# State-space and convolution layer with a routed mixture-of-experts feed-forward block

A Trainium2 kernel in raw Bass, and a series of changes to it. Each change is traced through the code, then its result is given.

The kernel projects 264 tokens through strips of weights held in a four-slot ring, runs a gated convolution and a diagonal state-space recurrence, normalises, and then sends the tokens through 64 routed experts and a shared one. The expert part goes in visits of two experts: PE multiplies gathered rows by `gu` weights into PSUM bank 0, ACT and DVE form the gated product, PE applies the `dn` weights into banks 4 and 5, and the next visit's `combine` scatters the result back by tokens. DVE adds the eight combined chunks into `acc`, while PE turns the rows and selects the indices for coming visits. SP refills the weight slots, and Pool gathers the rows by index. All engines run their own streams and are ordered only by counted semaphores such as `gu_done`, `hx_ready`, `combined`, `added` and `y_split`.

## The inputs

The reference program's inputs, by name, type and shape:

~~~text
x_prompt: float32 [1, 256, 1024]
x_sample: float32 [8, 1, 1024]
state_conv: float32 [1, 8, 2, 1024]
state_ssm_re: float32 [1, 8, 64, 64]
state_ssm_im: float32 [1, 8, 64, 64]
w_in: float32 [1, 1024, 6144]
b_in: float32 [1, 6144]
conv_w: float32 [1, 3, 1024]
w_conv_out: float32 [1, 1024, 1024]
a_re: float32 [1, 64, 64]
a_im: float32 [1, 64, 64]
log_dt: float32 [1, 64]
ssm_b_re: float32 [1, 64, 64, 16]
ssm_b_im: float32 [1, 64, 64, 16]
ssm_c_re: float32 [1, 64, 16, 64]
ssm_c_im: float32 [1, 64, 16, 64]
ssm_d: float32 [1, 1024]
w_glu: float32 [1, 1024, 1024]
b_glu: float32 [1, 1024]
w_ssm_out: float32 [1, 1024, 1024]
w_o: float32 [1, 1024, 1024]
ln1_g: float32 [1, 1024]
ln1_b: float32 [1, 1024]
w_router: float32 [1, 1024, 64]
router_bias: float32 [1, 64]
w_gate: float32 [1, 64, 1024, 256]
w_up: float32 [1, 64, 1024, 256]
w_down: float32 [1, 64, 256, 1024]
ws_gate: float32 [1, 1024, 256]
ws_up: float32 [1, 1024, 256]
ws_down: float32 [1, 256, 1024]
ln2_g: float32 [1, 1024]
ln2_b: float32 [1, 1024]
~~~

## The kernel

This version passes the check below. Parts that the changes do not touch are left out, as marked.

~~~python
from contextlib import ExitStack
import numpy as np
import concourse.bass as bass
from concourse import mybir
ALU = mybir.AluOpType
ACT = mybir.ActivationFunctionType
AX = mybir.AxisListType
F32 = mybir.dt.float32
I32 = mybir.dt.int32
BF16 = mybir.dt.bfloat16
F32R = mybir.dt.float32r
P = 128
D = 1024
KC = D // P
LP = 256
NS = 8
T = LP + NS
G, H, N = 64, 16, 64
NT = G * N // P
PB = P // 32
SEG = 64
NSEG = LP // SEG
SS = NS // NSEG
ROW = SEG + SS
HC = KC // 2
E = 64
F = 256
FC = F // P
TOPK, RG, TOPG = 8, 8, 4
EG = E // RG
ROUTED_SCALE = 2.5
EPS = 1e-5
ALPHA = 2.0 ** 0.25
TC = 3
US, CG, XC, BG, GA, GB, CONV, GLU, SSM, OUT = (i * KC for i in range(10))
STRIPS = 10 * KC
RING = 4
UNIT = 2
UNITS = NT // UNIT
TURN_AT = 6
X_FROM = CG + 4
Y_FIRST = 6
Y_AFTER = {51: (0, Y_FIRST), 55: (Y_FIRST, KC)}
GELU_AFTER = [52, 52, 53, 53, 54, 54, 55, 55]
X_PARTS = 4
V_BIN = 0
V_BGLU = V_BIN + 6 * KC
V_CW = V_BGLU + KC
V_D = V_CW + 3 * KC
V_LN = V_D + KC
V_ARE = V_LN + 4 * KC
V_AIM = V_ARE + NT
V_LDT = V_AIM + NT
V_RB = V_LDT + NT
NV = V_RB + E
EXP_C = [1.0 / 5040, 1.0 / 720, 1.0 / 120, 1.0 / 24, 1.0 / 6, 0.5, 1.0, 1.0]
LN2_HI, LN2_LO = 0.693359375, -2.12194440e-4
PI2_A, PI2_B, PI2_C = 6.28125, 1.9350051879882812e-03, 3.0199159819567e-07
MAGIC = 12582912.0
GONE = -1e30
class Steps:
    def __init__(self, eng, sem):
        self.eng, self.sem, self.n = eng, sem, 0
    def did(self, ins):
        ins.then_inc(self.sem, 1)
        self.n += 1
        return self.n
    def settle(self):
        self.eng.wait_ge(self.sem, self.n)
def build(nc, x_t, w_front, vecs, b_sm, c_sm, h0, conv_state, w_router, w_gu, w_dn,
          o_y, o_conv_p, o_conv_s, o_ssm_p, o_ssm_s):
    with ExitStack() as ctx:
        def sb(name, shape, dt=F32):
            return ctx.enter_context(nc.sbuf_tensor(name, shape, dt))
        def sem(name):
            return ctx.enter_context(nc.semaphore(name))
        def carve(flat, *shapes):
            at, out = 0, []
            for shape in shapes:
                n = int(np.prod(shape))
                names = "abcd"[:len(shape)]
                v = flat[:, at:at + n].rearrange(f"p ({' '.join(names)}) -> p {' '.join(names)}", **{m: k for m, k in zip(names, shape)})
                out.append(v)
                at += n
            assert at <= flat.shape[1], (at, flat.shape)
            return out
        SL = 64
        SLOTS = 4
        PAIRS = E // 2
        BIG = float(1 << 20)
        GU_BANK = 0
        SUM_BANKS = (1, 7, 4, 5)
        SUMS = len(SUM_BANKS)
        MEAN_BANK, SQUARE_BANK = (4, 2), (5, 6)
        SHARED_BANKS = (7, 4, 5, 1)
        TOTAL_BANK = 3
        LAST_BANKS = (3, 6, 1, 7, 0, 5, 4, 3)
        vec = sb("vec", [P, NV])
        ident = sb("ident", [P, P])
        ones = sb("ones", [P, P])
        tri = sb("tri", [P, P])
        tri16 = sb("tri16", [P, P], BF16)
# ... lines 103 to 138 left out
        SLOT_PAIRS = ((4, 5), (0, 1), (2, 3))
        DOWN_PAIRS = ((4, 5), (0, 1), (2, 3), (7, 5), (0, 1), (2, 3))
# ... lines 141 to 145 left out
        S, = carve(s_flat.bitcast(BF16), (2, TC, 2 * SL))
        pk, = carve(pk_flat.bitcast(BF16), (TC, E))
        wr_g = y_flat[:, D:D + KC * E].rearrange("p (k e) -> p k e", k=KC)
        HT = T - P
# ... lines 150 to 155 left out
        POOL_SQUARES = 4
        strip_sums, weight_sum = (sml[:].rearrange("p a t -> p (a t)")[:, a:b] for a, b in ((0, KC * KC), (2 * NT, 2 * NT + KC)))
        tok = [P, P, NS]
        x_dram = nc.dram_tensor("x_rows_dram", [T, D], F32, kind="Internal").ap()
# ... lines 160 to 162 left out
        psum = ctx.enter_context(nc.psum_tensor("banks", [P, 8, 512], F32))
        X_BANKS = (psum[:, 0:2], psum[:, 2:4], psum[:, 4:6])
# ... lines 165 to 228 left out
        lists_ready = sem("lists_ready")
        iotas_ready = sem("iotas_ready")
        gathers_cleared = sem("gathers_cleared")
        shared_gu = sem("shared_gu")
        shared_mid = sem("shared_gu_first_halves")
        shared_silu = sem("shared_silu")
        shared_h = sem("shared_h")
        shared_dn = sem("shared_dn")
        shared_used = sem("shared_used")
        gu_in = [sem(f"gu_slot{i}_loaded") for i in range(6)]
        dn_in = [sem(f"dn_slot{i}_loaded") for i in range(8)]
        dve_idx = sem("dve_idx")
        shifted = sem("positions_shifted")
        select_ready = sem("select_ready")
        selected = sem("selected")
        idx_ready = sem("idx_ready")
        gathered = [sem(f"gathered{i}") for i in range(2)]
        turned = sem("turned")
        xg_ready = sem("xg_ready")
        gu_done = sem("gu_done")
        silu_done = sem("silu_done")
        hx_ready = sem("hx_ready")
        dn_done = sem("dn_done")
        gain_ready = sem("gain_ready")
        first_term = sem("first_term_ready")
        y_split = sem("y_split")
        last_dn = sem("last_dn_half_done")
        last_rows = sem("last_rows_ready")
        channels_summed = sem("channels_summed")
# ... lines 258 to 271 left out
        def over_segments(table, k):
            return table[:, UNIT * k:UNIT * k + UNIT].rearrange("p (o t) s -> p o t s", o=1).broadcast_to([P, NSEG, UNIT, SEG])
        def by_segments(ap):
            return ap.rearrange("p t (g s) -> p g t s", s=SEG)
        def half_prod(k, i):
            return (prod, prod_odd)[k // 2 % 2][:, k % 2, i].rearrange("p (g t s) -> p g t s", t=UNIT, s=SEG)
        def sine_product(c, u, r):
            return prod[:, c % 2, 2 * u + r].rearrange("p (g t s) -> p g t s", t=UNIT, s=SEG)
        def prompt_part(r, k):
            return xt[:, r, :, UNIT * k:UNIT * k + UNIT, 0:SEG]
        def samples(ap):
            return ap.rearrange("p t (g i) -> p g t i", i=SS)
        def strip_count(n):
            return 16 * (n // RING + (0 if n % RING < 2 else 1))
        with nc.Block() as block:
            PER_TURN = 6
            TURNS = (PAIRS - 2) // PER_TURN
            MORE = (6, 5, 5, 6)
            MOST = TURNS + sum(MORE)
            assert 2 + PER_TURN * TURNS == PAIRS and len(MORE) == T // SL
            def n_turns(eng):
                eng.wait_ge(lists_ready, 1)
                return eng.value_load(rounds[0:1, 0:1], min_val=TURNS, max_val=MOST)
            QUARTERS = 4
            SHARED_AT = (None, (0, 1), (2,), (3,), (4,), (5,), (6, 7))
            @block.sync
            def _(sp):
# ... lines 299 to 304 left out
                for h in range(2):
                    sp.dma_start(ring[:, 1, HC * h:HC * h + HC], w_front[1, :, P * HC * h:P * HC * (h + 1)]).then_inc(second_strip[h], 16)
                sp.dma_start(ring[:, 2], w_front[2]).then_inc(slot_loaded[2], 16)
                sp.dma_start(b_in_sm, b_sm).then_inc(s_b, 16)
                sp.dma_start(ring[:, 3], w_front[3]).then_inc(slot_loaded[3], 16)
                sp.dma_start(h0s, h0).then_inc(s_h0, 16)
                sp.dma_start(cst[:], conv_state).then_inc(s_cst, 16)
                sp.dma_start(cS, c_sm).then_inc(s_c, 16)
                def load_gu(s, w, halves=range(2)):
                    for h in halves:
                        sp.dma_start(gu[s][:, HC * h:HC * h + HC], w[:, HC * 2 * F * h:HC * 2 * F * (h + 1)]).then_inc(gu_in[s], 16)
                parts = [("gu", 2, 0), ("dn", 2, 0), ("gu", 3, 1), ("dn", 3, 1), ("gu", 0, 4), ("dn", 4, 2), ("gu", 4, 2), ("dn", 5, 3), ("gu", E, 3), ("dn", E, 6)]
                pieces = [(kind, e, s, h) for kind, e, s in parts for h in range(2 if kind == "gu" else 1)]
                for n in range(RING, STRIPS):
                    sp.wait_ge(strips_done, n - RING + 1)
                    if n - RING >= OUT:
                        sp.wait_ge(weights_summed, n - RING - OUT + 1)
                    sp.dma_start(ring[:, n % RING], w_front[n]).then_inc(slot_loaded[n % RING], 16)
                    if n == CONV + RING:
                        sp.wait_ge(u_ready, 1)
# ... lines 325 to 342 left out
                sp.wait_ge(weights_summed, KC)
                load_gu(5, w_gu[1])
                sp.dma_start(dn[4], w_dn[0]).then_inc(dn_in[4], 16)
                sp.wait_ge(stat_out, 2)
# ... lines 347 to 349 left out
                for c in range(TC):
                    sp.wait_ge(xrow_ready, c + 1)
                    sp.dma_start(x_dram[c * P:c * P + tok[c]], xrow[c][0:tok[c]]).then_inc(rows_stored, 16)
                sp.wait_ge(shared_mid, 1)
                sp.wait_ge(gathered[0], 16)
                load_gu(3, w_gu[5], [0])
                sp.wait_ge(shared_gu, 2 * FC)
                load_gu(3, w_gu[5], [1])
                def refill(it, slots, downs, experts):
                    sp.wait_ge(gu_done, it + 1)
                    for s, e in zip(slots, experts):
                        sp.dma_start(gu[s], w_gu[bass.ds(e, 1)].rearrange("o p f -> (o p) f")).then_inc(gu_in[s], 16)
                    sp.wait_ge(dn_done, it + 1)
                    for s, e in zip(downs, experts):
                        if s is not None:
                            sp.dma_start(dn[s], w_dn[bass.ds(e, 1)].rearrange("o p f -> (o p) f")).then_inc(dn_in[s], 16)
                sp.wait_ge(lists_ready, 1)
                refills = sp.value_load(rounds[0:1, 1:2], min_val=TURNS - 1, max_val=MOST - 1)
                for it in range(5):
                    refill(it, SLOT_PAIRS[it % 3], DOWN_PAIRS[(it + 3) % 6] if it else (None, 5), [2 * it + 6, 2 * it + 7])
                with sp.Fori(0, refills) as q:
                    for k in range(5, 5 + PER_TURN):
                        refill(q * PER_TURN + k, SLOT_PAIRS[k % 3], DOWN_PAIRS[(k + 3) % 6], [(q * (2 * PER_TURN) + (2 * k + 6 + j)) % E for j in range(2)])
                for h in range(KC // 2):
                    sp.wait_ge(y_ready, 2 * h + 2)
# ... lines 375 to 379 left out
            def _(pool):
# ... lines 381 to 418 left out
                pool.memset(pk, 0.0).then_inc(constants_ready, 1)
                pool.memset(val[:, :, :, 1, 2], 0.0).then_inc(constants_ready, 1)
                for c in range(TC):
                    pool.memset(val[:, c, :, 1, 1], float(P * c)).then_inc(constants_ready, 1)
                pool.wait_ge(iotas_ready, 3)
                pool.tensor_copy(val[:, :, :, 1, 0], tokid[:, 0:1].rearrange("p (c o) -> p c o", o=1).broadcast_to([P, TC, E])).then_inc(constants_ready, 1)
                pool.iota(token_no, pattern=[[1, T]], base=1, channel_multiplier=0, allow_small_or_imprecise_dtypes=True).then_inc(numbers_ready, 1)
                pool.wait_ge(rows_stored, 16 * TC)
                pool.wait_ge(gathers_cleared, 1)
                last_x = pool.to_reg(T - 1)
                def gather(u):
                    pool.sem_inc(rows_moved, 1)
                    pool.indirect_dma_start(x_rows, None, x_dram, bass.IndirectOffsetOnAxis(ap=idx[:, u:u + 1], axis=0),
                                            bounds_check=last_x, oob_is_err=False).then_inc(gathered[u], 16)
# ... lines 433 to 438 left out
                def gather_next(it, u):
                    pool.wait_ge(idx_ready, it + 3)
                    pool.wait_ge(turned, it + 2)
                    gather(u)
# ... lines 443 to 445 left out
                last = pool.snap(turns * (PER_TURN * KC) + 1)
                pool.wait_ge(added, last)
                chosen = pool.snap(turns * PER_TURN + 3)
                pool.wait_ge(selected, chosen)
                pool.tensor_tensor(four_sums, acc[:, 0:HC], acc[:, HC:KC], ALU.add).then_inc(channels_summed, 1)
                pool.wait_ge(channels_summed, 1)
                pool.tensor_tensor(two_sums, four_sums[:, 0:2], four_sums[:, 2:4], ALU.add).then_inc(channels_summed, 1)
# ... lines 453 to 460 left out
            def _(act):
# ... lines 462 to 466 left out
                def projected(n, out, func):
                    act.wait_ge(strips_done, n + 1)
                    act.activation(out[:, n % KC], psum[:, 6 + n % 2, 0:T], func,
                                   bias=vec[:, V_BIN + n:V_BIN + n + 1]).then_inc(bank_free[n % 2], 1)
# ... lines 471 to 488 left out
                def gelu(c):
                    act.wait_ge(y_used, c + 1)
                    act.activation(us[:, c], us[:, c], ACT.Gelu_apprx_tanh).then_inc(z_ready, 1)
# ... lines 492 to 502 left out
                def squares(nth, src):
                    if nth == 0:
                        act.activation(sml[0:1, 22, 0:1], ones[0:1, 0:1], ACT.Abs_reciprocal_sqrt)
                    for n in range(KC):
                        act.wait_ge(centered, nth * KC + n + 1)
                        act.activation(sq[:, n], src[:, n], ACT.Square).then_inc(squared, 1)
                    act.wait_ge(eps_ready, 1)
                    act.wait_ge(stat_out, 2 * nth + 2)
                    act.activation(mu[:, 1], psum[:, SQUARE_BANK[nth], 0:T], ACT.Abs_reciprocal_sqrt, bias=eps, scale=1.0 / D).then_inc(std_ready, 1)
# ... lines 512 to 529 left out
                def rows_in(it):
                    act.wait_ge(turned, it)
                    act.activation(xg.rearrange("p (b k) s -> p b (k s)", b=2), psum[:, 2:4], ACT.Copy).then_inc(xg_ready, 1)
# ... lines 533 to 538 left out
                for n in range(KC):
                    act.activation(acc[:, n], x1[:, n], ACT.Copy, scale=ALPHA).then_inc(acc_ready, 1)
                def visit(it, u, first=False, last=False):
                    act.wait_ge(gu_done, it + 1)
                    if first:
                        act.wait_ge(shared_h, FC)
                    else:
                        act.wait_ge(hx_ready, it)
                    act.activation(sil_sl, psum[:, GU_BANK, 0:F], ACT.Silu).then_inc(silu_done, 1)
                    act.wait_ge(h_turned, it + 1)
                    act.activation(hT_sl.rearrange("p f s -> p (f s)"), psum[:, GU_BANK, 0:FC * 2 * SL], ACT.Copy).then_inc(hT_ready, 1)
                    if not last:
                        rows_in(it + 2)
                    if last:
                        act.wait_ge(gain_ready, it + 1)
                        act.activation(sml[0:1, 22, 0:1], ones[0:1, 0:1], ACT.Abs_reciprocal_sqrt)
                        act.wait_ge(last_dn, 2)
                        act.wait_ge(row_means, 1)
                        for q in range(QUARTERS):
                            cols = slice(D // QUARTERS * q, D // QUARTERS * (q + 1))
                            act.activation(y_rest[:, cols], psum[:, 4 + q // 2, D // QUARTERS * (q % 2):D // QUARTERS * (q % 2 + 1)], ACT.Identity,
                                           bias=row_bias, scale=gain[:, u]).then_inc(last_rows, 1)
                        return
                    act.wait_ge(dn_done, it + 1)
                    act.wait_ge(gain_ready, it + 1)
                    act.activation(y_pair[:, 0], psum[:, 4:6].rearrange("p b f -> p (b f)"), ACT.Copy, scale=gain[:, u]).then_inc(first_term, 1)
# ... lines 565 to 574 left out
            def _(dve):
                st = Steps(dve, dve_own)
                def do(ins):
                    st.did(ins)
                    st.settle()
                V = vec
                a_re, a_im, ldt = (V[:, c:c + NT] for c in (V_ARE, V_AIM, V_LDT))
                S_ = [sml[:, i] for i in range(24)]
                dt_, ard, aid, mag, lr, li, fr, fi = S_[0:8]
                sin_, cos_, t0, t1, t2, t3 = S_[8:14]
                def exp(out, x):
                    do(dve.tensor_scalar(t0, x, 1.4426950408889634, MAGIC, ALU.mult, ALU.add))
                    do(dve.tensor_scalar(t0, t0, -MAGIC, None, ALU.add))
                    do(dve.tensor_scalar(t0, t0, -126.0, 127.0, ALU.max, ALU.min))
                    do(dve.scalar_tensor_tensor(t1, t0, -LN2_HI, x, ALU.mult, ALU.add))
                    do(dve.scalar_tensor_tensor(t1, t0, -LN2_LO, t1, ALU.mult, ALU.add))
                    do(dve.tensor_scalar(t2, t1, EXP_C[0], None, ALU.mult))
                    for c in EXP_C[1:-1]:
                        do(dve.scalar_tensor_tensor(t2, t2, c, t1, ALU.add, ALU.mult))
                    do(dve.tensor_scalar(t3.bitcast(I32), t0, 127.0, 8388608.0, ALU.add, ALU.mult))
                    do(dve.scalar_tensor_tensor(out, t2, EXP_C[-1], t3, ALU.add, ALU.mult))
# ... lines 596 to 626 left out
                def wide(v, m):
                    return v.rearrange("p (t o) -> p t o", o=1).broadcast_to([P, NT, m])
# ... lines 629 to 674 left out
                def turned_back(c, r):
                    for j in range(2):
# ... lines 677 to 687 left out
                        if r == 1:
                            last.then_inc(demod_done, 1)
                        s_in = xt[:, r, :, at, SEG:ROW]
                        dve.tensor_tensor(s_in, s_in, samples(banks[:, :, LP:T]), ALU.add).then_inc(bx_used, 1)
                for c in range(KC):
                    for r in range(2):
# ... lines 694 to 733 left out
                def skip_added(c):
                    dve.wait_ge(y_ready_ssm, c + 1)
                    y = psum[:, c % Y_FIRST, 0:T].rearrange("p (g s) -> p g s", s=ROW)
                    u_p = us[:, c, 0:LP].rearrange("p (g s) -> p g s", s=SEG)
                    u_s = us[:, c, LP:T].rearrange("p (g i) -> p g i", i=SS)
                    skip = V[:, V_D + c:V_D + c + 1]
                    dve.scalar_tensor_tensor(u_p, u_p, skip, y[:, :, 0:SEG], ALU.mult, ALU.add)
                    dve.scalar_tensor_tensor(u_s, u_s, skip, y[:, :, SEG:ROW], ALU.mult, ALU.add).then_inc(y_used, 1)
# ... lines 742 to 747 left out
                    def cw(k, n):
                        return V[:, V_CW + k * KC + n:V_CW + k * KC + n + 1]
# ... lines 750 to 783 left out
                def sum_weights(n):
                    dve.wait_ge(slot_loaded[n % RING], strip_count(n))
                    dve.tensor_reduce(strip_sums.rearrange("p (n k) -> p n k", n=KC)[:, n - OUT], ring[:, n % RING], AX.X, ALU.add).then_inc(weights_summed, 1)
                def sum_inputs(first, end):
                    for k in range(first, end):
                        do(dve.scalar_tensor_tensor(mu[:, 2], bgb[:, k], weight_sum[:, k:k + 1], mu[:, 2], ALU.mult, ALU.add))
                def residual(n):
                    dve.wait_ge(strips_done, n + 1)
                    dve.scalar_tensor_tensor(xcb[:, n % KC], xT[:, n % KC], ALPHA, psum[:, 6 + n % 2, 0:T], ALU.mult, ALU.add).then_inc(bank_free[n % 2], 1)
# ... lines 793 to 816 left out
                def center(nth, src, n):
                    dve.wait_ge(stat_out, 2 * nth + 1)
                    dve.scalar_tensor_tensor(src[:, n], psum[:, MEAN_BANK[nth], 0:T], -1.0 / D, src[:, n], ALU.mult, ALU.add).then_inc(centered, 1)
                def deviation(nth):
                    dve.wait_ge(centered, KC * (nth + 1))
                    dve.wait_ge(std_ready, nth + 1)
                    do(dve.scalar_tensor_tensor(mu[:, 2], psum[:, SQUARE_BANK[nth], 0:T], D * EPS, mu[:, 1], ALU.add, ALU.mult))
                    do(dve.scalar_tensor_tensor(mu[:, 2], mu[:, 2], -0.5 / D, mu[:, 1], ALU.mult, ALU.mult))
                    do(dve.scalar_tensor_tensor(mu[:, 0], mu[:, 2], 1.5, mu[:, 1], ALU.add, ALU.mult))
# ... lines 826 to 880 left out
                do(dve.tensor_tensor(pos, psum[:, 6, 0:TC * E].rearrange("p (c e) -> p c e", c=TC), left, ALU.add))
                def select(u, pair, nth):
                    p2 = pos[:, :, bass.ds(pair * 2, 2)]
                    dve.tensor_tensor(S[:, u].rearrange("p c (j s) -> p c j s", j=2),
                                      iota[:, u].rearrange("p (c j s) -> p c j s", c=1, j=1).broadcast_to([P, TC, 2, SL]),
                                      p2.rearrange("p c (j s) -> p c j s", s=1).broadcast_to([P, TC, 2, SL]), ALU.is_equal).then_inc(select_ready, 1)
                    dve.wait_ge(select_ready, nth)
                    dve.tensor_scalar(p2, p2, -float(SL), None, ALU.add).then_inc(shifted, 1)
                def number(u, base):
                    dve.wait_ge(dve_idx, base + 2)
                    dve.tensor_scalar(dest[:, u], meta[:, u, 1:2], 0.0, BIG, ALU.is_equal, ALU.mult).then_inc(dve_idx, 1)
                    dve.wait_ge(dve_idx, base + 3)
                    dve.scalar_tensor_tensor(idx[:, u:u + 1], meta[:, u, 1:2], -1.0, dest[:, u], ALU.add, ALU.add).then_inc(idx_ready, 1)
                def indices(u, base):
                    for j in range(2):
                        h = slice(SL * j, SL * j + SL)
                        dve.tensor_reduce(meta[h, u], psum[h, 6, 6 * j:6 * j + 6].rearrange("p (q v) -> p q v", q=2), AX.X, ALU.add).then_inc(dve_idx, 1)
                    number(u, base)
                dve.wait_ge(iotas_ready, 3)
                for u in range(2):
                    if u:
                        do(dve.tensor_reduce(cm, psum[:, TOTAL_BANK, 0:E], AX.X, ALU.max))
                    select(u, u, u + 1)
                    dve.wait_ge(selected, u + 1)
                    for j in range(2):
                        h = slice(SL * j, SL * j + SL)
                        dve.tensor_reduce(meta[h, u, 1:2], psum[h, 6, 3 * j:3 * j + 3], AX.X, ALU.add).then_inc(dve_idx, 1)
                    number(u, 3 * u)
                for i, more in enumerate(MORE):
                    st.did(dve.tensor_scalar(over[:, i:i + 1], cm, float(SL * (i + 1)), float(more), ALU.is_gt, ALU.mult))
                st.settle()
                do(dve.tensor_reduce(cm, over, AX.X, ALU.add))
                st.did(dve.tensor_scalar(rounds[:, 0:1], cm, 1.0, float(TURNS), ALU.mult, ALU.add))
                do(dve.tensor_scalar(rounds[:, 1:2], cm, 1.0, float(TURNS - 1), ALU.mult, ALU.add))
# ... lines 915 to 924 left out
                for u in range(2):
                    dve.wait_ge(weights_out, u + 1)
                    for j in range(2):
                        h = slice(SL * j, SL * j + SL)
                        dve.tensor_reduce(meta[h, u, 0:1], psum[h, 6, 3 * j:3 * j + 3], AX.X, ALU.add).then_inc(weights_read, 1)
                for f in range(FC):
                    dve.wait_ge(shared_silu, f + 1)
# ... lines 932 to 936 left out
                dve.wait_ge(weights_read, 4)
                def add(n, first, bank):
                    dve.wait_ge(combined, first + (n + 1))
                    dve.tensor_tensor(acc[:, n], acc[:, n], psum[:, bank, 0:T], ALU.add).then_inc(added, 1)
                def visit(it, u, before=None, last=False):
                    if last:
                        dve.wait_ge(dn_done, it)
                        dve.tensor_reduce(row_sum[:, 0], psum[:, 4:6].rearrange("p b f -> p (b f)"), AX.X, ALU.add).then_inc(rows_read, 1)
                    dve.wait_ge(idx_ready, it + 1)
                    dve.tensor_scalar(sw_last if last else sw[:, u], token_no, meta[:, u, 1:2], None, ALU.is_equal).then_inc(sw_ready, 1)
                    dve.tensor_copy(gain[:, u], meta[:, u, 0:1]).then_inc(gain_ready, 1)
                    if not last:
                        dve.wait_ge(selected, it + 1)
                        dve.wait_ge(shifted, it + 2)
                        select(u, (it + 2) % PAIRS, it + 3)
                    if last:
                        dve.wait_ge(channels_summed, 3)
                        dve.wait_ge(rows_read, 1)
                        do(dve.tensor_tensor(gain_sum, row_sum[:, 0], gain[:, 1 - u], ALU.mult))
                        dve.scalar_tensor_tensor(both_sums, sw[:, 1 - u], gain_sum, channel_sum, ALU.mult, ALU.add).then_inc(rows_summed, 1)
                        dve.wait_ge(gain_ready, it + 1)
                        do(dve.tensor_scalar(mean_gain, gain[:, u], -1.0 / D, None, ALU.mult))
                    if before is not None:
                        dve.wait_ge(added, before + 1)
                        for n in range(SUMS):
                            add(n, before, SUM_BANKS[n % SUMS])
                    dve.wait_ge(silu_done, it + 1)
                    dve.tensor_tensor(h_sl, sil_sl, psum[:, GU_BANK, F:2 * F], ALU.mult).then_inc(hx_ready, 1)
                    if before is not None:
                        for n in range(SUMS, KC):
                            add(n, before, SUM_BANKS[n % SUMS])
                    if not last:
                        dve.wait_ge(selected, it + 3)
                        dve.wait_ge(turned, it + 1)
                        dve.wait_ge(sw_ready, it + 1)
                        dve.wait_ge(gain_ready, it + 1)
                        indices(u, it * 3 + 6)
                    if last:
                        return
                    dve.wait_ge(first_term, it + 1)
                    dve.scalar_tensor_tensor(y_pair[:, 1], psum[:, 4:6].rearrange("p b f -> p (b f)"), gain[:, u], y_pair[:, 0], ALU.mult, ALU.subtract).then_inc(y_split, 1)
                visit(0, 0)
                dve.wait_ge(acc_ready, KC)
                dve.sem_inc(added, 1)
                with dve.Fori(0, turns) as q:
                    for k in range(1, 1 + PER_TURN):
                        visit(q * PER_TURN + k, k % 2, before=q * (PER_TURN * KC) + KC * (k - 1))
                visit(turns * PER_TURN + 1, 1, before=turns * (PER_TURN * KC), last=True)
                last = dve.snap(turns * (PER_TURN * KC) + KC)
                dve.wait_ge(added, last + 1)
                dve.wait_ge(stat_out, 3)
                for n in range(KC):
                    dve.scalar_tensor_tensor(acc[:, n], psum[:, MEAN_BANK[1], 0:T], -1.0 / D, acc[:, n], ALU.mult, ALU.add).then_inc(sum_centered, 1)
                for h in range(2):
                    dve.wait_ge(last_dn, h + 1)
                    do(dve.tensor_reduce(row_sum[:, h], psum[:, 4 + h, :], AX.X, ALU.add))
                dve.scalar_tensor_tensor(row_bias, row_sum[:, 0], row_sum[:, 1], mean_gain, ALU.add, ALU.mult).then_inc(row_means, 1)
                for n in range(KC):
                    dve.wait_ge(sum_centered, n + 1)
                    dve.wait_ge(combined, last + (n + 1))
                    dve.tensor_tensor(acc[:, n], acc[:, n], psum[:, LAST_BANKS[n], 0:T], ALU.add).then_inc(centered, 1)
                deviation(1)
# ... lines 999 to 1001 left out
            def _(pe):
                def strip(n, rhs, rhs_ready=None, between=None):
# ... lines 1004 to 1006 left out
                    for k in range(KC):
# ... lines 1008 to 1011 left out
                        if n == 1 and k % HC == 0:
                            pe.wait_ge(second_strip[k // HC], 16)
                        ins = pe.matmul(psum[:, 6 + n % 2, 0:T], ring[:, n % RING, k], rhs[:, k], start=(k == 0), stop=(k == KC - 1))
                        if k == KC - 1:
# ... lines 1016 to 1029 left out
                def outputs(c):
                    pe.wait_ge(rot_done, PB // UNIT * (c + 1))
                    if c >= Y_FIRST:
                        pe.wait_ge(y_used, c - Y_FIRST + 1)
                    y = psum[:, c % Y_FIRST, 0:T]
                    for r in range(2):
                        for i in range(PB):
                            ins = pe.matmul(y[32 * i:32 * i + 32], cS[:, r, PB * c + i], xt[:, r, :, PB * c + i], start=(r == 0), stop=(r == 1))
                    ins.then_inc(y_ready_ssm, 1)
                def keep_warm(n, bank):
                    for _ in range(n):
                        pe.matmul(psum[:, bank, 0:P], ident[:], ident[:], start=True, stop=True)
# ... lines 1042 to 1053 left out
                    def inputs_between(k, n=n):
                        if k % HC == HC - 1:
                            state_inputs(n - X_FROM, k // HC)
# ... lines 1057 to 1069 left out
                for n in range(OUT, STRIPS):
                    if n == STRIPS - 1:
                        pe.wait_ge(mean_parts, 1)
                        pe.matmul(psum[:, MEAN_BANK[0], 0:T], ones[:], mu[:, 2], start=True, stop=True).then_inc(stat_out, 1)
                    strip(n, bgb, rhs_ready=m_ready if n == OUT else None)
                def logits(first, end):
                    for k in range(first, end):
                        pe.wait_ge(centered, k + 1)
                        for half, tokens in enumerate((slice(0, HT), slice(P, T))):
                            ins = pe.matmul(psum[E * half:E * half + E, 0, 0:HT], wr_g[:, k], r_[:, k, tokens], start=(k == 0), stop=(k == KC - 1))
                    return ins
# ... lines 1081 to 1092 left out
                def turn_scores():
                    pe.wait_ge(scores_ready, 1)
                    for c, (half, at) in enumerate(((0, 0), (1, 0), (1, P))):
                        rows = slice(E * half, E * half + E)
                        ins = pe.transpose(scores_in[:, c], scores_t[rows, at:at + P], ident[rows, rows])
                    ins.then_inc(scores_turned, 1)
                def shared_in(f, first, end):
                    for k in range(first, end):
                        ins = pe.matmul(psum[:, SHARED_BANKS[f], 0:T], gu[3][:, k, f * P:f * P + P], x1[:, k], start=(k == 0), stop=(k == KC - 1))
                    if end == KC:
                        ins.then_inc(shared_gu, 1)
                    return ins
                def turn_x1(c, k):
                    return pe.transpose(psum[0:tok[c], 2 * (c % 2) + k // 4, (k % 4) * P:(k % 4) * P + P], x1[:, k, c * P:c * P + tok[c]], ident[:])
                keep_warm(6, 2)
                turn_scores()
                pe.wait_ge(gu_in[3], 16 * 2)
                for k in range(KC):
                    pe.wait_ge(x1_ready, k + 1)
                    for c in range(2):
                        ins = turn_x1(c, k)
                        if k == KC - 1:
                            ins.then_inc(xrow_turned, 1)
                    shared_in(0, k, k + 1)
                shared_in(1, 0, HC)
                pe.wait_ge(xrow_ready, 1)
                for k in range(KC):
# ... lines 1120 to 1124 left out
                for c in range(TC + 1):
                    for b in range(min(c + 1, TC)):
                        ins = pe.matmul(psum[:, 6, c * E:c * E + E] if c < TC else psum[:, TOTAL_BANK, 0:E], tri16[:] if b == c else ones16[:], pk[:, b], start=(b == 0), stop=(b == min(c, TC - 1)))
                ins.then_inc(counted, 1)
                def select_part(u, q, out):
                    for c in range(TC):
                        ins = pe.matmul(psum[:, 6, 0:6], S[:, u, c], val[:, c, u * 2:u * 2 + 2, q], start=(c == 0), stop=(c == TC - 1))
                    ins.then_inc(out, 1)
                def select(u, pair):
                    for c in range(TC):
                        ins = pe.matmul(psum[:, 6, 0:12], S[:, u, c], val[:, c, bass.ds(pair * 2, 2)].rearrange("p e q v -> p (e q v)"), start=(c == 0), stop=(c == TC - 1))
                    ins.then_inc(selected, 1)
                def turn():
                    for k in range(KC):
                        ins = pe.transpose(psum[:, 2 + k // 4, (k % 4) * P:(k % 4) * P + P], x_rows[:, k * P:k * P + P], ident[:])
                    ins.then_inc(turned, 1)
                shared_in(2, 0, HC)
                pe.wait_ge(select_ready, 1)
                select_part(0, 1, selected)
                pe.wait_ge(xrow_ready, TC)
                shared_in(3, 0, HC).then_inc(shared_mid, 1)
                pe.wait_ge(select_ready, 2)
                pe.wait_ge(idx_ready, 1)
                select_part(1, 1, selected)
                shared_in(1, HC, KC)
                shared_in(2, HC, KC)
                pe.wait_ge(gathered[0], 16)
# ... lines 1152 to 1154 left out
                select_part(0, 0, weights_out)
                shared_in(3, HC, KC)
                pe.wait_ge(weights_read, 2)
                select_part(1, 0, weights_out)
                turns = n_turns(pe)
                def combine_chunk(n, u, bank, shared=False):
                    for term in range(2):
                        ins = pe.matmul(psum[:, bank, 0:T], y_pair[:, term, n * P:n * P + P], sw[:, u], start=(term == 0 and not shared), stop=(term == 1))
                    ins.then_inc(combined, 1)
                def shared_down(n, bank):
                    for f in range(FC):
                        ins = pe.matmul(psum[:, bank, 0:T], dn[6][:, f, n * P:n * P + P], hT[:, f], start=(f == 0), stop=False)
                    return ins
                def combine(u, first, shared):
                    for n in range(KC):
                        if n >= SUMS:
                            pe.wait_ge(added, first + (n - SUMS + 2))
                        if n in shared:
                            pe.wait_ge(dn_in[6], 16)
                            shared_down(n, SUM_BANKS[n % SUMS])
                        combine_chunk(n, u, SUM_BANKS[n % SUMS], shared=(n in shared))
                def visit(it, u, slots, downs, loaded, first_down=None, before=None, gathers=None, shared=()):
                    pe.wait_ge(xg_ready, it + 1)
                    for k in range(KC):
                        for j in range(2):
                            if k == 0:
                                pe.wait_ge(gu_in[slots[j]], loaded + 16 + (16 * 2 if slots[j] == 3 else 0))
                            ins = pe.matmul(psum[SL * j:SL * j + SL, GU_BANK, :], xg[:, k, SL * j:SL * j + SL], gu[slots[j]][:, k],
                                            start=(k == 0), stop=(k == KC - 1))
                    ins.then_inc(gu_done, 1)
                    if before is not None:
                        pe.wait_ge(y_split, it)
                        pe.wait_ge(sw_ready, it)
                        if gathers is None:
                            pe.wait_ge(rows_read, 1)
                        combine(1 - u, before, shared)
                    pe.wait_ge(hx_ready, it + 1)
                    for f in range(FC):
                        ins = pe.transpose(psum[:, GU_BANK, f * P:f * P + P], h_sl[:, f * P:f * P + P], ident[:])
                    ins.then_inc(h_turned, 1)
                    if gathers is not None:
                        pe.wait_ge(gathered[1 - u], gathers)
                        turn()
                        pe.wait_ge(select_ready, it + 3)
                        pe.wait_ge(idx_ready, it + 2)
                        pe.wait_ge(weights_read, 4)
                        select(u, (it + 2) % PAIRS)
                    if before is None:
                        pe.wait_ge(shared_h, FC)
                    if gathers is None:
                        pe.wait_ge(rows_summed, 1)
                        pe.matmul(psum[:, MEAN_BANK[1], 0:T], ones[:], both_sums, start=True, stop=True).then_inc(stat_out, 1)
                    for j in range(2):
                        pe.wait_ge(dn_in[downs[j]], loaded if downs[j] != 4 and downs[j] != 7 else first_down)
                    pe.wait_ge(hT_ready, it + 1)
                    if before is not None:
                        pe.wait_ge(added, before + (KC + 1))
                    for h in range(2):
                        for f in range(FC):
                            for j in range(2):
                                ins = pe.matmul(psum[SL * j:SL * j + SL, 4 + h, :], hT_sl[:, f, SL * j:SL * j + SL],
                                                dn[downs[j]][:, f, h * 512:h * 512 + 512], start=(f == 0), stop=(f == FC - 1))
                        if gathers is None:
                            ins.then_inc(last_dn, 1)
                    if gathers is not None:
                        ins.then_inc(dn_done, 1)
                def turn_of_pairs(q, shared):
                    for k in range(1, 1 + PER_TURN):
                        visit(q * PER_TURN + k, k % 2, SLOT_PAIRS[k % 3], DOWN_PAIRS[k % 6], q * 32 + (16 * (k // 3) + 16), q * 16 + (16 if k == 3 else 32),
                              before=q * (PER_TURN * KC) + KC * (k - 1), gathers=q * 48 + 16 * ((k + 1) // 2 + 1), shared=SHARED_AT[k] if shared else ())
                earlier = pe.value_load(rounds[0:1, 1:2], min_val=TURNS - 1, max_val=MOST - 1)
                visit(0, 0, SLOT_PAIRS[0], DOWN_PAIRS[0], 16, 16, gathers=16)
                with pe.Fori(0, earlier) as q:
                    turn_of_pairs(q, False)
                turn_of_pairs(earlier, True)
                visit(turns * PER_TURN + 1, 1, SLOT_PAIRS[1], DOWN_PAIRS[1], turns * 32 + 16, before=turns * (PER_TURN * KC))
                pairs = pe.snap(turns * PER_TURN + 2)
                pe.wait_ge(sw_ready, pairs)
                for n in range(KC):
                    pe.wait_ge(last_rows, QUARTERS if LAST_BANKS[n] in (4, 5) else 1 + n // 2)
                    if LAST_BANKS[n] in LAST_BANKS[:n]:
                        pe.wait_ge(centered, KC + LAST_BANKS.index(LAST_BANKS[n]) + 1)
                    pe.matmul(psum[:, LAST_BANKS[n], 0:T], y_rest[:, n * P:n * P + P], sw_last, start=True, stop=True).then_inc(combined, 1)
                for k in range(POOL_SQUARES, KC):
                    pe.wait_ge(squared, KC + k + 1)
                    pe.matmul(psum[:, SQUARE_BANK[1], 0:T], ones[:], sq[:, k], start=(k == POOL_SQUARES), stop=False)
                pe.wait_ge(last_squares_summed, POOL_SQUARES - 1)
                pe.matmul(psum[:, SQUARE_BANK[1], 0:T], ones[:], sq[:, 0], start=False, stop=True).then_inc(stat_out, 1)
def kernel(x_prompt, x_sample, state_conv, state_ssm_re, state_ssm_im,
# ... lines 1244 to 1249 left out
    def a(x):
        return np.asarray(x)
    def chunks(v):
        return np.moveaxis(a(v).reshape(v.shape[:-1] + (KC, P)), -1, 0)
    def strips(w):
        return a(w).reshape(KC, P, -1, P).transpose(2, 1, 0, 3)
    def by_state(v):
        v = a(v).reshape(v.shape[:-2] + (NT, P))
        return np.moveaxis(v, -1, 0)
# ... lines 1259 to 1279 left out
    def experts_in(g, u, n):
        w = np.concatenate([a(g).reshape(n, KC, P, F), a(u).reshape(n, KC, P, F)], axis=3)
        return w.transpose(0, 2, 1, 3).reshape(n, P, KC * 2 * F)
    def experts_out(w, n):
        return a(w).reshape(n, FC, P, D).transpose(0, 2, 1, 3).reshape(n, P, FC * D)
# ... lines 1285 to 1299 left out
    for name in arrays:
        arrays[name] = np.ascontiguousarray(arrays[name])
        args[name] = nc.dram_tensor(name, arrays[name].shape, F32, kind="ExternalInput").ap()
    for name, shape in outs.items():
        args[name] = nc.dram_tensor(name, shape, F32, kind="ExternalOutput").ap()
# ... lines 1305 to 1315 left out
~~~

## The check

Each version is built for the chip and then run in the instruction-level simulator with its race detector on. The run must end, and the outputs must be finite and agree with the reference within bounds. A version can fail by a data race (a PSUM bank conflict among them), a semaphore race, a deadlock, NaN or inf, wrong values, a read of memory that it has not written, or a refusal by the build. The simulator fills memory that was never written with NaN and refuses most reads of bytes that still belong to an earlier tile.

## Change 1, to the kernel above

~~~diff
--- before.py
+++ after.py
@@ -235,7 +235,7 @@
         shared_h = sem("shared_h")
         shared_dn = sem("shared_dn")
         shared_used = sem("shared_used")
-        gu_in = [sem(f"gu_slot{i}_loaded") for i in range(6)]
+        gu_in = [[sem(f"gu_slot{i}_half{h}_loaded") for h in range(2)] for i in range(6)]
         dn_in = [sem(f"dn_slot{i}_loaded") for i in range(8)]
         dve_idx = sem("dve_idx")
         shifted = sem("positions_shifted")
@@ -245,6 +245,7 @@
         gathered = [sem(f"gathered{i}") for i in range(2)]
         turned = sem("turned")
         xg_ready = sem("xg_ready")
+        gu_mid = sem("gu_first_half_done")
         gu_done = sem("gu_done")
         silu_done = sem("silu_done")
         hx_ready = sem("hx_ready")
@@ -312,7 +313,7 @@
                 sp.dma_start(cS, c_sm).then_inc(s_c, 16)
                 def load_gu(s, w, halves=range(2)):
                     for h in halves:
-                        sp.dma_start(gu[s][:, HC * h:HC * h + HC], w[:, HC * 2 * F * h:HC * 2 * F * (h + 1)]).then_inc(gu_in[s], 16)
+                        sp.dma_start(gu[s][:, HC * h:HC * h + HC], w[:, HC * 2 * F * h:HC * 2 * F * (h + 1)]).then_inc(gu_in[s][h], 16)
                 parts = [("gu", 2, 0), ("dn", 2, 0), ("gu", 3, 1), ("dn", 3, 1), ("gu", 0, 4), ("dn", 4, 2), ("gu", 4, 2), ("dn", 5, 3), ("gu", E, 3), ("dn", E, 6)]
                 pieces = [(kind, e, s, h) for kind, e, s in parts for h in range(2 if kind == "gu" else 1)]
                 for n in range(RING, STRIPS):
@@ -356,9 +357,10 @@
                 sp.wait_ge(shared_gu, 2 * FC)
                 load_gu(3, w_gu[5], [1])
                 def refill(it, slots, downs, experts):
-                    sp.wait_ge(gu_done, it + 1)
-                    for s, e in zip(slots, experts):
-                        sp.dma_start(gu[s], w_gu[bass.ds(e, 1)].rearrange("o p f -> (o p) f")).then_inc(gu_in[s], 16)
+                    for h, through in enumerate((gu_mid, gu_done)):
+                        sp.wait_ge(through, it + 1)
+                        for s, e in zip(slots, experts):
+                            sp.dma_start(gu[s][:, HC * h:HC * h + HC], w_gu[bass.ds(e, 1), :, HC * 2 * F * h:HC * 2 * F * (h + 1)].rearrange("o p f -> (o p) f")).then_inc(gu_in[s][h], 16)
                     sp.wait_ge(dn_done, it + 1)
                     for s, e in zip(downs, experts):
                         if s is not None:
@@ -1106,7 +1108,8 @@
                     return pe.transpose(psum[0:tok[c], 2 * (c % 2) + k // 4, (k % 4) * P:(k % 4) * P + P], x1[:, k, c * P:c * P + tok[c]], ident[:])
                 keep_warm(6, 2)
                 turn_scores()
-                pe.wait_ge(gu_in[3], 16 * 2)
+                for h in range(2):
+                    pe.wait_ge(gu_in[3][h], 16)
                 for k in range(KC):
                     pe.wait_ge(x1_ready, k + 1)
                     for c in range(2):
@@ -1177,10 +1180,12 @@
                     pe.wait_ge(xg_ready, it + 1)
                     for k in range(KC):
                         for j in range(2):
-                            if k == 0:
-                                pe.wait_ge(gu_in[slots[j]], loaded + 16 + (16 * 2 if slots[j] == 3 else 0))
+                            if k % HC == 0:
+                                pe.wait_ge(gu_in[slots[j]][k // HC], loaded + (16 if slots[j] == 3 else 0))
                             ins = pe.matmul(psum[SL * j:SL * j + SL, GU_BANK, :], xg[:, k, SL * j:SL * j + SL], gu[slots[j]][:, k],
                                             start=(k == 0), stop=(k == KC - 1))
+                        if k == HC - 1:
+                            ins.then_inc(gu_mid, 1)
                     ins.then_inc(gu_done, 1)
                     if before is not None:
                         pe.wait_ge(y_split, it)
~~~

The change gives each half of a `gu` slot its own `gu_in` semaphore, adds `gu_mid`, and lets `refill` load the first halves before the second. Two things are to be checked: whether each `gu_in[s][h]` count that PE awaits, slot 3's included, implies that the wanted half has landed, and whether `gu_mid` rises only after the last read of both first halves.

Each half load adds 16 to its own `gu_in[s][h]`. Visit 0 waits for `loaded` = 16 on slots 4 and 5. k = 1 waits for 16 on slots 0 and 1, and k = 2 for 16 on slot 2 but 32 on slot 3, which holds the shared weights before `w_gu[5]`. At k = 3 the wait is 32, the second load, and each q adds 32 for two reloads per turn. A half is reloaded only behind `gu_mid`, `gu_done`, `shared_mid` or `shared_gu`, which PE raises after awaiting the earlier load. With one load in flight per semaphore, a full count means that this half has landed.

`gu_mid` is raised by the second matmul of k = 3, which is `HC - 1`. The Trainium skill's page "TensorE: Matmul & The Clock Gate" states that matmuls complete in program order, so all eight reads of rows 0 to 3 in both slots are over. The other eight matmuls read rows 4 to 7, which `refill` overwrites only after `gu_done`. Both counts rise once per visit, matching `it + 1`.

Verdict: it passes the check.

Result: the version passed the check.

## Change 2, on top of change 1

~~~diff
--- before.py
+++ after.py
@@ -89,8 +89,9 @@
         PAIRS = E // 2
         BIG = float(1 << 20)
         GU_BANK = 0
-        SUM_BANKS = (1, 7, 4, 5)
-        SUMS = len(SUM_BANKS)
+        CHUNK_BANKS = (1, 2, 3, 4, 5, 7, 6, 1)
+        ADDED_FIRST = 3
+        SELECT_BANK, SELECT_AT = 7, T
         MEAN_BANK, SQUARE_BANK = (4, 2), (5, 6)
         SHARED_BANKS = (7, 4, 5, 1)
         TOTAL_BANK = 3
@@ -896,7 +897,7 @@
                 def indices(u, base):
                     for j in range(2):
                         h = slice(SL * j, SL * j + SL)
-                        dve.tensor_reduce(meta[h, u], psum[h, 6, 6 * j:6 * j + 6].rearrange("p (q v) -> p q v", q=2), AX.X, ALU.add).then_inc(dve_idx, 1)
+                        dve.tensor_reduce(meta[h, u], psum[h, SELECT_BANK, SELECT_AT + 6 * j:SELECT_AT + 6 * j + 6].rearrange("p (q v) -> p q v", q=2), AX.X, ALU.add).then_inc(dve_idx, 1)
                     number(u, base)
                 dve.wait_ge(iotas_ready, 3)
                 for u in range(2):
@@ -960,13 +961,13 @@
                         do(dve.tensor_scalar(mean_gain, gain[:, u], -1.0 / D, None, ALU.mult))
                     if before is not None:
                         dve.wait_ge(added, before + 1)
-                        for n in range(SUMS):
-                            add(n, before, SUM_BANKS[n % SUMS])
+                        for n in range(ADDED_FIRST):
+                            add(n, before, CHUNK_BANKS[n])
                     dve.wait_ge(silu_done, it + 1)
                     dve.tensor_tensor(h_sl, sil_sl, psum[:, GU_BANK, F:2 * F], ALU.mult).then_inc(hx_ready, 1)
                     if before is not None:
-                        for n in range(SUMS, KC):
-                            add(n, before, SUM_BANKS[n % SUMS])
+                        for n in range(ADDED_FIRST, KC):
+                            add(n, before, CHUNK_BANKS[n])
                     if not last:
                         dve.wait_ge(selected, it + 3)
                         dve.wait_ge(turned, it + 1)
@@ -1135,7 +1136,7 @@
                     ins.then_inc(out, 1)
                 def select(u, pair):
                     for c in range(TC):
-                        ins = pe.matmul(psum[:, 6, 0:12], S[:, u, c], val[:, c, bass.ds(pair * 2, 2)].rearrange("p e q v -> p (e q v)"), start=(c == 0), stop=(c == TC - 1))
+                        ins = pe.matmul(psum[:, SELECT_BANK, SELECT_AT:SELECT_AT + 12], S[:, u, c], val[:, c, bass.ds(pair * 2, 2)].rearrange("p e q v -> p (e q v)"), start=(c == 0), stop=(c == TC - 1))
                     ins.then_inc(selected, 1)
                 def turn():
                     for k in range(KC):
@@ -1170,12 +1171,15 @@
                     return ins
                 def combine(u, first, shared):
                     for n in range(KC):
-                        if n >= SUMS:
-                            pe.wait_ge(added, first + (n - SUMS + 2))
+                        if CHUNK_BANKS[n] in CHUNK_BANKS[:n]:
+                            pe.wait_ge(added, first + (CHUNK_BANKS.index(CHUNK_BANKS[n]) + 2))
                         if n in shared:
                             pe.wait_ge(dn_in[6], 16)
-                            shared_down(n, SUM_BANKS[n % SUMS])
-                        combine_chunk(n, u, SUM_BANKS[n % SUMS], shared=(n in shared))
+                            shared_down(n, CHUNK_BANKS[n])
+                        combine_chunk(n, u, CHUNK_BANKS[n], shared=(n in shared))
+                def banks_added(first, *banks):
+                    last = max(n for n in range(KC) if CHUNK_BANKS[n] in banks)
+                    pe.wait_ge(added, first + (last + 2))
                 def visit(it, u, slots, downs, loaded, first_down=None, before=None, gathers=None, shared=()):
                     pe.wait_ge(xg_ready, it + 1)
                     for k in range(KC):
@@ -1199,6 +1203,8 @@
                     ins.then_inc(h_turned, 1)
                     if gathers is not None:
                         pe.wait_ge(gathered[1 - u], gathers)
+                        if before is not None:
+                            banks_added(before, 2, 3)
                         turn()
                         pe.wait_ge(select_ready, it + 3)
                         pe.wait_ge(idx_ready, it + 2)
@@ -1208,12 +1214,13 @@
                         pe.wait_ge(shared_h, FC)
                     if gathers is None:
                         pe.wait_ge(rows_summed, 1)
+                        banks_added(before, MEAN_BANK[1])
                         pe.matmul(psum[:, MEAN_BANK[1], 0:T], ones[:], both_sums, start=True, stop=True).then_inc(stat_out, 1)
                     for j in range(2):
                         pe.wait_ge(dn_in[downs[j]], loaded if downs[j] != 4 and downs[j] != 7 else first_down)
                     pe.wait_ge(hT_ready, it + 1)
                     if before is not None:
-                        pe.wait_ge(added, before + (KC + 1))
+                        banks_added(before, 4, 5)
                     for h in range(2):
                         for f in range(FC):
                             for j in range(2):
@@ -1235,6 +1242,8 @@
                 visit(turns * PER_TURN + 1, 1, SLOT_PAIRS[1], DOWN_PAIRS[1], turns * 32 + 16, before=turns * (PER_TURN * KC))
                 pairs = pe.snap(turns * PER_TURN + 2)
                 pe.wait_ge(sw_ready, pairs)
+                all_added = pe.snap(turns * (PER_TURN * KC) + (KC + 1))
+                pe.wait_ge(added, all_added)
                 for n in range(KC):
                     pe.wait_ge(last_rows, QUARTERS if LAST_BANKS[n] in (4, 5) else 1 + n // 2)
                     if LAST_BANKS[n] in LAST_BANKS[:n]:
~~~

The change spreads the eight combine chunks over seven PSUM banks, moves `select`'s output into bank 7, and replaces the full `added` wait with per-bank waits. Two things are to be checked: whether no other engine can be reading bank 7 while `select` writes at `SELECT_AT`, and whether banks 2 and 3 pass between `rows_in`, `combine`, `add` and `turn` without overlap.

`combine` puts chunk 5 into bank 7, and `select` then writes columns 264 to 275 of that bank. DVE reads chunk 5 in an add that stands behind `h_sl`, since `ADDED_FIRST` is 3, and that raises `added` to before + 7. PE's waits ahead of `select` are before + 2 for the second use of bank 1, `hx_ready` at it + 1, covering adds 0 to 2, and `banks_added(before, 2, 3)`, which is before + 4. `select_ready` at it + 3 is raised ahead of the adds, and `idx_ready` at it + 2 in an earlier visit, as are `y_split` at it and the index behind `gathered[1 - u]`. None reaches add 5. In visit 1 PE can write bank 7 while DVE reads it. The columns differ, but the Trainium skill's page "PSUM — Partial Sum Buffer" says that two engines collide per bank and quadrant, whichever bytes they touch.

Banks 2 and 3 are ordered: `xg_ready` at it + 1 precedes `combine`, before + 4 covers chunks 1 and 2 ahead of `turn`, and `rows_in` awaits `turned`. The collision in bank 7 remains.

Verdict: it fails with a data race.

Result: the version failed with a data race.

~~~text
PsumBankConflict: PSUM bank conflict (core 0): PE WRITE(banks) and the earlier DVE READ(banks) both use PSUM bank 7, partitions 0-31, and nothing orders them: the earlier instruction is DVE instruction #602 and engine PE is only synchronized with DVE instructions through #599. Two engines may not access one 2048-byte PSUM bank within the same 32-partition quadrant at the same time, reads included and whether or not their bytes overlap (here partitions 0-127 on DVE and 0-127 on PE): the bank is one single-ported RAM per partition and the hardware does not arbitrate. On trn2 the NEFF runs to completion and NRT reports TRAINIUM_NC_ERROR_TYPE_PSUM_COLLISION (NRT_EXEC_COMPLETED_WITH_ERR, code 1004), a colliding read can return corrupted data and a colliding Activation or DVE write is mostly dropped; measured for every pairing of a PE write, an Activation read or write and a DVE read or write in one block, clean across quadrants and across banks. Order the two with a semaphore wait, or put them on different banks. (neuron-cc's scheduler fences such pairs, in a pass concourse does not run; Tile serializes the accesses to each PSUM bank.)
[cut]
~~~

## Change 3, on top of change 1

~~~diff
--- before.py
+++ after.py
@@ -89,8 +89,8 @@
         PAIRS = E // 2
         BIG = float(1 << 20)
         GU_BANK = 0
-        SUM_BANKS = (1, 7, 4, 5)
-        SUMS = len(SUM_BANKS)
+        CHUNK_BANKS = (1, 7, 2, 3, 4, 5, 1, 7)
+        ADDED_FIRST = 3
         MEAN_BANK, SQUARE_BANK = (4, 2), (5, 6)
         SHARED_BANKS = (7, 4, 5, 1)
         TOTAL_BANK = 3
@@ -960,13 +960,13 @@
                         do(dve.tensor_scalar(mean_gain, gain[:, u], -1.0 / D, None, ALU.mult))
                     if before is not None:
                         dve.wait_ge(added, before + 1)
-                        for n in range(SUMS):
-                            add(n, before, SUM_BANKS[n % SUMS])
+                        for n in range(ADDED_FIRST):
+                            add(n, before, CHUNK_BANKS[n])
                     dve.wait_ge(silu_done, it + 1)
                     dve.tensor_tensor(h_sl, sil_sl, psum[:, GU_BANK, F:2 * F], ALU.mult).then_inc(hx_ready, 1)
                     if before is not None:
-                        for n in range(SUMS, KC):
-                            add(n, before, SUM_BANKS[n % SUMS])
+                        for n in range(ADDED_FIRST, KC):
+                            add(n, before, CHUNK_BANKS[n])
                     if not last:
                         dve.wait_ge(selected, it + 3)
                         dve.wait_ge(turned, it + 1)
@@ -1170,12 +1170,15 @@
                     return ins
                 def combine(u, first, shared):
                     for n in range(KC):
-                        if n >= SUMS:
-                            pe.wait_ge(added, first + (n - SUMS + 2))
+                        if CHUNK_BANKS[n] in CHUNK_BANKS[:n]:
+                            pe.wait_ge(added, first + (CHUNK_BANKS.index(CHUNK_BANKS[n]) + 2))
                         if n in shared:
                             pe.wait_ge(dn_in[6], 16)
-                            shared_down(n, SUM_BANKS[n % SUMS])
-                        combine_chunk(n, u, SUM_BANKS[n % SUMS], shared=(n in shared))
+                            shared_down(n, CHUNK_BANKS[n])
+                        combine_chunk(n, u, CHUNK_BANKS[n], shared=(n in shared))
+                def banks_added(first, *banks):
+                    last = max(n for n in range(KC) if CHUNK_BANKS[n] in banks)
+                    pe.wait_ge(added, first + (last + 2))
                 def visit(it, u, slots, downs, loaded, first_down=None, before=None, gathers=None, shared=()):
                     pe.wait_ge(xg_ready, it + 1)
                     for k in range(KC):
@@ -1213,7 +1216,7 @@
                         pe.wait_ge(dn_in[downs[j]], loaded if downs[j] != 4 and downs[j] != 7 else first_down)
                     pe.wait_ge(hT_ready, it + 1)
                     if before is not None:
-                        pe.wait_ge(added, before + (KC + 1))
+                        banks_added(before, 4, 5)
                     for h in range(2):
                         for f in range(FC):
                             for j in range(2):
@@ -1235,6 +1238,8 @@
                 visit(turns * PER_TURN + 1, 1, SLOT_PAIRS[1], DOWN_PAIRS[1], turns * 32 + 16, before=turns * (PER_TURN * KC))
                 pairs = pe.snap(turns * PER_TURN + 2)
                 pe.wait_ge(sw_ready, pairs)
+                all_added = pe.snap(turns * (PER_TURN * KC) + (KC + 1))
+                pe.wait_ge(added, all_added)
                 for n in range(KC):
                     pe.wait_ge(last_rows, QUARTERS if LAST_BANKS[n] in (4, 5) else 1 + n // 2)
                     if LAST_BANKS[n] in LAST_BANKS[:n]:
~~~

The change spreads the combine chunks over banks 1, 7, 2, 3, 4 and 5, adds three before `h_sl`, and narrows the wait before the down matmuls to banks 4 and 5. Two things are to be checked: whether the chunks in banks 2 and 3 are added before `turn` overwrites them, and whether the next `combine` rewrites banks 1 and 7 only after their last adds.

`combine` puts chunk 2 into bank 2 and chunk 3 into bank 3. DVE adds chunks 0 to 2, computes `h_sl`, then adds chunks 3 to 7, so add 3 raises `added` to before + 5. In `turn`, transposes k = 0 to 3 write bank 2 and k = 4 to 7 write bank 3. PE's earlier waits are before + 2 and before + 3, for the second use of banks 1 and 7, and `hx_ready` at it + 1, which covers adds 0 to 2. `gathered[1 - u]` reaches no further, because this visit's own index is computed only after the `select` that follows `turn`. Chunk 2 is safe, but nothing covers add 3. In visit 1 PE can transpose into bank 3 while DVE still reads chunk 3 there.

Banks 1 and 7 last hold chunks 6 and 7, beyond the before + 7 of `banks_added(before, 4, 5)`. The next `combine` waits for `y_split`, raised behind all eight adds on DVE's strict FIFO queue. That reuse is ordered, while bank 3 is overwritten unordered.

Verdict: it fails with a data race.

Result: the version failed with a data race.

~~~text
PsumBankConflict: PSUM bank conflict (core 0): PE WRITE(banks) and the earlier DVE READ(banks) both use PSUM bank 3, partitions 0-31, and nothing orders them: the earlier instruction is DVE instruction #600 and engine PE is only synchronized with DVE instructions through #599. Two engines may not access one 2048-byte PSUM bank within the same 32-partition quadrant at the same time, reads included and whether or not their bytes overlap (here partitions 0-127 on DVE and 0-127 on PE): the bank is one single-ported RAM per partition and the hardware does not arbitrate. On trn2 the NEFF runs to completion and NRT reports TRAINIUM_NC_ERROR_TYPE_PSUM_COLLISION (NRT_EXEC_COMPLETED_WITH_ERR, code 1004), a colliding read can return corrupted data and a colliding Activation or DVE write is mostly dropped; measured for every pairing of a PE write, an Activation read or write and a DVE read or write in one block, clean across quadrants and across banks. Order the two with a semaphore wait, or put them on different banks. (neuron-cc's scheduler fences such pairs, in a pass concourse does not run; Tile serializes the accesses to each PSUM bank.)
[cut]
~~~

## Change 4, on top of change 1

~~~diff
--- before.py
+++ after.py
@@ -89,8 +89,8 @@
         PAIRS = E // 2
         BIG = float(1 << 20)
         GU_BANK = 0
-        SUM_BANKS = (1, 7, 4, 5)
-        SUMS = len(SUM_BANKS)
+        CHUNK_BANKS = (1, 7, 2, 3, 4, 5, 1, 7)
+        ADDED_FIRST = 3
         MEAN_BANK, SQUARE_BANK = (4, 2), (5, 6)
         SHARED_BANKS = (7, 4, 5, 1)
         TOTAL_BANK = 3
@@ -960,13 +960,13 @@
                         do(dve.tensor_scalar(mean_gain, gain[:, u], -1.0 / D, None, ALU.mult))
                     if before is not None:
                         dve.wait_ge(added, before + 1)
-                        for n in range(SUMS):
-                            add(n, before, SUM_BANKS[n % SUMS])
+                        for n in range(ADDED_FIRST):
+                            add(n, before, CHUNK_BANKS[n])
                     dve.wait_ge(silu_done, it + 1)
                     dve.tensor_tensor(h_sl, sil_sl, psum[:, GU_BANK, F:2 * F], ALU.mult).then_inc(hx_ready, 1)
                     if before is not None:
-                        for n in range(SUMS, KC):
-                            add(n, before, SUM_BANKS[n % SUMS])
+                        for n in range(ADDED_FIRST, KC):
+                            add(n, before, CHUNK_BANKS[n])
                     if not last:
                         dve.wait_ge(selected, it + 3)
                         dve.wait_ge(turned, it + 1)
@@ -1170,12 +1170,15 @@
                     return ins
                 def combine(u, first, shared):
                     for n in range(KC):
-                        if n >= SUMS:
-                            pe.wait_ge(added, first + (n - SUMS + 2))
+                        if CHUNK_BANKS[n] in CHUNK_BANKS[:n]:
+                            pe.wait_ge(added, first + (CHUNK_BANKS.index(CHUNK_BANKS[n]) + 2))
                         if n in shared:
                             pe.wait_ge(dn_in[6], 16)
-                            shared_down(n, SUM_BANKS[n % SUMS])
-                        combine_chunk(n, u, SUM_BANKS[n % SUMS], shared=(n in shared))
+                            shared_down(n, CHUNK_BANKS[n])
+                        combine_chunk(n, u, CHUNK_BANKS[n], shared=(n in shared))
+                def banks_added(first, *banks):
+                    last = max(n for n in range(KC) if CHUNK_BANKS[n] in banks)
+                    pe.wait_ge(added, first + (last + 2))
                 def visit(it, u, slots, downs, loaded, first_down=None, before=None, gathers=None, shared=()):
                     pe.wait_ge(xg_ready, it + 1)
                     for k in range(KC):
@@ -1199,6 +1202,8 @@
                     ins.then_inc(h_turned, 1)
                     if gathers is not None:
                         pe.wait_ge(gathered[1 - u], gathers)
+                        if before is not None:
+                            banks_added(before, 2, 3)
                         turn()
                         pe.wait_ge(select_ready, it + 3)
                         pe.wait_ge(idx_ready, it + 2)
@@ -1208,6 +1213,7 @@
                         pe.wait_ge(shared_h, FC)
                     if gathers is None:
                         pe.wait_ge(rows_summed, 1)
+                        banks_added(before, MEAN_BANK[1])
                         pe.matmul(psum[:, MEAN_BANK[1], 0:T], ones[:], both_sums, start=True, stop=True).then_inc(stat_out, 1)
                     for j in range(2):
                         pe.wait_ge(dn_in[downs[j]], loaded if downs[j] != 4 and downs[j] != 7 else first_down)
~~~

The change spreads the combine chunks over banks 1, 7, 2, 3, 4 and 5, with new `added` waits before `turn` and the `MEAN_BANK[1]` matmul. Two things are to be checked: whether `combine` writes banks 2 and 3 only after `rows_in` has read them, and whether DVE can reach every `added` count that PE awaits without needing PE's later work.

In visit it, PE's `turn` raises `turned` to it + 2, and ACT's `rows_in(it + 2)` waits for that count, copies `psum[:, 2:4]` and raises `xg_ready`. PE's next visit awaits that copy's count before its first matmul, hence before `combine` writes chunks 2 and 3 into banks 2 and 3. The banks return to `turn` after `banks_added(before, 2, 3)`: the last such chunk is 3, so the wait is before + 5, the count that add 3 leaves. Reads and writes alternate.

PE awaits before + 2 and before + 3 in `combine`, the counts that the first adds from banks 1 and 7 leave, before + 5 at `turn`, before + 4 for `MEAN_BANK[1]` in the last visit, and before + 9 ahead of the down matmuls. Adds 0 to 2 need chunks 0 to 2, which PE issues without any `added` wait. Adds 3 to 7 follow `h_sl`, whose Silu needs `gu_done` at it + 1, raised before `combine`, and `hx_ready` at it. Chunk 7 needs only adds 0 and 1. DVE awaits `selected` at it + 3 after all eight adds, so every count is reached without later PE work.

Verdict: it passes the check.

Result: the version passed the check.
